# A change to a kernel

A Trainium2 kernel in raw Bass. Each change is traced through the code before it is run; then its result is given, and at the end why.

## The inputs

From the reference program:

~~~python
D_MODEL = 1024
BATCH = 1
SEQ = 256
DEPTH = 1
DEC_BATCH = 8
DEC_SEQ = 1
PAST_LEN = 2048
PAGE_SIZE = 128
HEAD_DIM = 64
N_HEADS = D_MODEL // HEAD_DIM
H_SB = N_HEADS // 2
H_DIL = N_HEADS - H_SB
D_SB = H_SB * HEAD_DIM
D_DIL = H_DIL * HEAD_DIM
ROT_DIM = HEAD_DIM // 4
ROPE_THETA = 500000.0
DILATED_PATTERNS = ((128, 1), (512, 4), (2048, 16))
WIN_MAX = max(w for w, _ in DILATED_PATTERNS)
Q_BLOCK = 128
SB_BIAS_INIT = -6.0
PEER_HEADS = 8
PEER_N_KEYS = 128
PEER_N_EXPERTS = PEER_N_KEYS * PEER_N_KEYS
PEER_D_KEY = 256
PEER_TOPK = 16
TOK_BLOCK = 128
NORM_EPS = 1e-6
kernel_name = "hymba_stickbreak_dilated_peer_step"
_drawn_inputs = setup_inputs
def setup_inputs(seed: int = 0) -> dict:
    key = jax.random.key(seed)
    ks = jax.random.split(key, 24)
    n_pages = PAST_LEN // PAGE_SIZE
    n_used = DEC_BATCH * n_pages
    n_phys = n_used + max(1, n_used // 4)
    buf = min(WIN_MAX, PAST_LEN)
    d_in = 3 * D_SB + 3 * D_DIL
    def nrm(k, shape, scale=1.0):
        return scale * jax.random.normal(k, shape, jnp.float32)
    page_table = jax.random.permutation(ks[0], n_phys)[:n_used].reshape(DEC_BATCH, n_pages).astype(jnp.int32)
    return {
        "x_prompt": nrm(ks[1], (BATCH, SEQ, D_MODEL)),
        "x_sample": nrm(ks[2], (DEC_BATCH, DEC_SEQ, D_MODEL)),
        "cache_sb_k": nrm(ks[3], (DEPTH, n_phys, PAGE_SIZE, H_SB, HEAD_DIM)),
        "cache_sb_v": nrm(ks[4], (DEPTH, n_phys, PAGE_SIZE, H_SB, HEAD_DIM)),
        "cache_dil_k": nrm(ks[5], (DEPTH, DEC_BATCH, buf, H_DIL, HEAD_DIM)),
        "cache_dil_v": nrm(ks[6], (DEPTH, DEC_BATCH, buf, H_DIL, HEAD_DIM)),
        "page_table": page_table,
        "c_prompt": nrm(ks[7], (BATCH, D_MODEL)),
        "c_sample": nrm(ks[8], (DEC_BATCH, D_MODEL)),
        "w_ada": nrm(ks[9], (DEPTH, D_MODEL, 6 * D_MODEL), 0.5 * D_MODEL ** -0.5),
        "b_ada": nrm(ks[10], (DEPTH, 6 * D_MODEL), 0.02),
        "norm_mix": 1.0 + nrm(ks[11], (DEPTH, D_MODEL), 0.02),
        "w_in": nrm(ks[12], (DEPTH, D_MODEL, d_in), D_MODEL ** -0.5),
        "sb_bias": SB_BIAS_INIT + nrm(ks[22], (DEPTH, H_SB), 0.1),
        "norm_out_sb": 1.0 + nrm(ks[13], (DEPTH, D_SB), 0.02),
        "norm_out_dil": 1.0 + nrm(ks[14], (DEPTH, D_DIL), 0.02),
        "w_out": nrm(ks[15], (DEPTH, D_MODEL, D_MODEL), D_MODEL ** -0.5),
        "norm_ffn": 1.0 + nrm(ks[16], (DEPTH, D_MODEL), 0.02),
        "w_peer_q": nrm(ks[17], (DEPTH, D_MODEL, PEER_HEADS * PEER_D_KEY), D_MODEL ** -0.5),
        "peer_sub_keys": nrm(ks[18], (DEPTH, PEER_HEADS, 2, PEER_N_KEYS, PEER_D_KEY // 2), (PEER_D_KEY // 2) ** -0.5),
        "peer_u": nrm(ks[19], (DEPTH, PEER_N_EXPERTS, D_MODEL), D_MODEL ** -0.5),
        "peer_v": nrm(ks[20], (DEPTH, PEER_N_EXPERTS, D_MODEL), PEER_HEADS ** -0.5),
        "norm_final": 1.0 + nrm(ks[21], (D_MODEL,), 0.02),
    }
def setup_inputs(seed=0):
    import zlib
    import numpy as np
    out = dict(_drawn_inputs(seed))
    spreads = {}
    factors = {'norm_mix': 2.949,
     'norm_out_sb': 8.0,
     'norm_out_dil': 8.0,
     'norm_ffn': 7.263,
     'norm_final': 2.753}
    for name, (base, spread) in spreads.items():
        noise = np.random.default_rng([zlib.crc32(name.encode()), seed]).standard_normal(out[name].shape)
        drawn = base * np.exp(spread * noise) if base else spread * noise
        out[name] = __import__('jax').numpy.asarray(drawn.astype(out[name].dtype))
    for name, factor in factors.items():
        out[name] = (out[name] * factor).astype(out[name].dtype)
    return out
~~~

## The kernel

This version passes the check below. Parts that the changes do not touch are left out, as marked.

~~~python
from contextlib import ExitStack
import numpy as np
import concourse.bass as bass
from concourse import mybir
F32 = mybir.dt.float32
I32 = mybir.dt.int32
U32 = mybir.dt.uint32
ALU = mybir.AluOpType
ACT = mybir.ActivationFunctionType
AX = mybir.AxisListType.X
P = 128
D = 1024
KC = D // P
SEQ = 256
NB = 8
NTOK = SEQ + NB
HD = 64
NH = 8
DG = NH * HD
NPG = 16
PAST = NPG * P
WC = 256
WSLOTS = 4
ADA_CH, QKV_CH, OUT_CH, PQ_CH = 6 * D // WC, 6 * DG // WC, D // WC, 2 * D // WC
QA, KA, VA, QB_, KB_, VB_ = (DG * n for n in range(6))
KVP = 2
KVS = 4
CPB = NPG // KVP
TOPK = 16
NKEY = 128
NSLOT = 8
DIL_ROWS = 96
UNITS = 2 * NH + 1
PAIRS = NB * NH
SHIFT1, SCALE1 = 2, 3
GATE1, SHIFT2, SCALE2, GATE2 = range(4)
EPS = 1e-6
SCALE = HD ** -0.5
LOWEST = -3.0e38
MASKED = -1.0e30
_CONST = {}
_at = 0
for _name, _n in (("ident", P), ("tri", P), ("ones", P), ("later", P), ("cnt", 384), ("dbias", 384),
                  ("scnt", 384), ("sbias", 384), ("rope", 48), ("hmask", DG), ("unit8", 64), ("rep8", 64), ("fold8", NB), ("iota", TOPK)):
    _CONST[_name] = (_at, _n)
    _at += _n
NCONST = _at
def constants():
    c = np.zeros((P, NCONST), np.float32)
    def put(name, a):
        at, n = _CONST[name]
        c[:a.shape[0], at:at + n] = a.reshape(a.shape[0], n)
    p, f = np.arange(P)[:, None], np.arange(P)[None, :]
    put("ident", (p == f).astype(np.float32))
    put("tri", (p >= f).astype(np.float32))
    put("ones", np.ones((P, P), np.float32))
    put("later", (p < f).astype(np.float32))
    def count(d):
        d = np.asarray(d)
        return sum(((d >= 0) & (d <= w) & (d % s == 0)).astype(np.float32) for w, s in ((128, 1), (512, 4), (2048, 16)))
    cnt = np.concatenate([count(p - f), count(P + p - f), count(p - f)], 1)
    put("cnt", cnt)
    put("dbias", np.where(cnt > 0, 0.0, MASKED).astype(np.float32))
    far = np.full(P, -1)
    mid, long = far.copy(), far.copy()
    mid[:DIL_ROWS] = 512 - 4 * np.arange(DIL_ROWS)
    mid[DIL_ROWS] = 0
    long[:DIL_ROWS] = 2048 - 16 * np.arange(DIL_ROWS)
    scnt = np.tile(count(np.concatenate([P - np.arange(P), mid, long])), (NB * NH, 1))
    put("scnt", scnt)
    put("sbias", np.where(scnt > 0, 0.0, MASKED).astype(np.float32))
    inv = np.float32(500000.0) ** (-np.arange(8, dtype=np.float32) / np.float32(8))
    pos = np.concatenate([np.arange(SEQ), np.full(P, PAST)]).astype(np.float32)
    ang = (pos[:, None] * inv[None, :]).astype(np.float32)
    rope = np.concatenate([np.cos(ang), np.sin(ang)], 1).reshape(3, P, 16).transpose(1, 0, 2)
    put("rope", np.ascontiguousarray(rope).astype(np.float32))
    put("hmask", (np.arange(NH)[:, None] == (np.arange(DG) // HD)[None, :]).astype(np.float32))
    put("unit8", np.tile(np.eye(8, dtype=np.float32).reshape(1, 64), (P, 1)))
    put("rep8", np.tile(np.eye(NB, dtype=np.float32), (1, NH)))
    put("fold8", np.tile(np.eye(NB, dtype=np.float32), (NH, 1)))
    put("iota", np.tile(np.arange(TOPK, dtype=np.float32), (P, 1)))
    return c
class Count:
    def __init__(self, sem, base=0):
        self.sem, self.base, self.n = sem, base, 0
    def inc(self, instruction):
        instruction.then_inc(self.sem, 1)
        self.n += 1
    def value(self):
        return self.base + self.n
    def wait(self, eng):
        eng.wait_ge(self.sem, self.value())
def build(nc, A):
    ctx = ExitStack()
    with ctx:
        def sb(name, shape, dt=F32):
            return ctx.enter_context(nc.sbuf_tensor(name, shape, dt))
        def sem(name):
            return ctx.enter_context(nc.semaphore(name))
        const = sb("const", [P, NCONST])
        def cst(name):
            at, n = _CONST[name]
            return const[:, at:at + n]
# ... lines 104 to 107 left out
        H = sb("H", [P, 3, D])
        HT = sb("HT", [P, KC * NTOK])
        QKV = sb("QKV", [P, 3, 6 * DG])
        R = sb("R", [P, NSLOT, 2 * D])
        Z = sb("Z", [P, 3, NPG * NB * NH])
# ... lines 113 to 124 left out
        selst = sb("selst", [NH, 2, NB])
        msk = sb("msk", [NH, DG])
        gall = sb("gall", [P, UNITS, TOPK])
        idx = sb("idx", [P, UNITS, TOPK], I32)
        idst = sb("idst", [P, 2, TOPK], I32)
        gst = sb("gst", [P, TOPK])
        dots = sb("dots", [P, TOPK])
        gel = sb("gel", [P, TOPK])
        wgt = sb("wgt", [P, TOPK])
        diag = sb("diag", [P, 4, P])
        hT = HT[:, :].rearrange("p (c n) -> p c n", c=KC)
        Rf = R[:, :, :].rearrange("p s n -> p (s n)")
        W = [R[:, s, :].rearrange("p (c n) -> p c n", c=KC) for s in range(WSLOTS)]
        KV = [Rf[:, WSLOTS * 2048 + s * 1024:WSLOTS * 2048 + (s + 1) * 1024].rearrange("p (g n) -> p g n", g=KVP)
              for s in range(KVS)]
        m_flat = m_all[:, :, :].rearrange("p s n -> p (s n)")
        DK = [m_flat[:, s * 3 * DG:(s + 1) * 3 * DG].rearrange("p (g n) -> p g n", g=3) for s in range(2)]
        subk = R[:, WSLOTS, :].rearrange("p (g n) -> p g n", g=16)
        QB = Rf[:, 6 * 2048:8 * 2048].rearrange("p (b n) -> p b n", b=NB)
        z4 = Z[:, 0, :].rearrange("p (g b h) -> p g b h", g=NPG, b=NB)
        z1, zt, zl = Z[:, 0, :], Z[:, 1, :], Z[:, 2, :]
        cwork = [Z[0:9, n, :] for n in range(3)]
        Hf = H[:, :, :].rearrange("p t n -> p (t n)")
        aw = [Hf[:, n * 768:(n + 1) * 768].rearrange("p (j n) -> p j n", j=2) for n in range(3)]
        stq = Hf[:, 2304:2560].rearrange("p (t n) -> p t n", t=2)
        stk = Hf[:, 2560:2816].rearrange("p (t n) -> p t n", t=2)
        qk = HT[:, 0:512]
        pT = HT[:, 512:1280].rearrange("p (j n) -> p j n", j=2)
        Qf = QKV[:, :, :].rearrange("p t n -> p (t n)")
        S = Qf[:, 0:UNITS * 2 * NKEY].rearrange("p (i c n) -> p i c n", i=UNITS, c=2)
        tw = Qf[:, 6144:9216]
        eq = Z[:, 0, 0:2 * 512].rearrange("p (j n) -> p j n", j=2)
        eqz = Z[:, 1, :]
        sc, rep, cand, crep, oh, oh2 = (tw[:, n * 256:(n + 1) * 256] for n in range(6))
        tsm = tw[:, 1536:2048]
        tv = [tsm[:, 0:16], tsm[:, 16:32]]
        tif = [tsm[:, 32:48], tsm[:, 48:64]]
        cv, ctop_d, ctop_e = tsm[:, 64:80], tsm[:, 80:96], tsm[:, 96:112]
        eidf, row_f, col_f, e1f, e2f = (tsm[:, 112 + 16 * n:128 + 16 * n] for n in range(5))
        tst = tsm[:, 200:204]
        tiu = [sb("tiu0", [P, TOPK], U32), sb("tiu1", [P, TOPK], U32)]
        ciu = sb("ciu", [P, TOPK], U32)
        cint = sb("cint", [P, 2, TOPK], U32)
        ps = ctx.enter_context(nc.psum_tensor("ps", [P, 8, 512], F32))
        names = """c_in x_in small_in w_used sel_ready ada_mm ada_ev bc_mm bc_ev cs_ready cT_mm cT_ev m1_ready
          h_ssq h_rt h_ready hT_mm hT_ev qkv_ev qb_mm qb_ev k_used rot_done new_out kv_out z_l z_abs z_suf
          z_s z_e zz_a dk_used qd_mm qd_ev dT_mm dm_ready de_ready dp_ready dU_mm pd_ev st_ready t_mm t_ev
          sc_mm s_l s_t s_L s_mm s_a s_e s_am o_mm o_ev d_zm d_e d_p d_tr d_pT d_o d_oe ast_ready v_used
          msk_ready oA_mm vd_used pdst_ready mskd_ready oB_mm mg_ready mg_mm mg_ev out_ev m2_ready bc2_mm
          bc2_ev pq_mm pq_ev score_mm score_ev top_done id_st g_st dot_done gel_done w_done diag_done
          e_used ff_ready f_rt y_ready y_out hr_mm hr_ev copied dve act
          kst dst sbs dis tks subk_in z_v topsm tope fin_in""".split()
        s = {n: sem(n) for n in names}
        w_ready = [sem(f"w_ready{n}") for n in range(WSLOTS)]
        k_ready = [sem(f"k_ready{n}") for n in range(KVS)]
        v_ready = [sem(f"v_ready{n}") for n in range(KVS)]
        dk_ready = [sem(f"dk_ready{n}") for n in range(2)]
        dv_ready = [sem(f"dv_ready{n}") for n in range(2)]
        e_ready = [sem(f"e_ready{n}") for n in range(NSLOT)]
        TP = [P, P, NB]
        DILS = ((0, P, bass.ds(PAST - P, P)), (1, DIL_ROWS, bass.ds(PAST - 512, DIL_ROWS, step=4)),
                (2, DIL_ROWS, bass.ds(0, DIL_ROWS, step=16)))
        block = ctx.enter_context(nc.Block())
        wait_value = {eng: eng.alloc_register("wait_value") for eng in (nc.vector, nc.tensor, nc.gpsimd)}
        def wait_apart(eng, semaphore, value):
            if not isinstance(value, int):
                eng.reg_mov(wait_value[eng], value)
                value = wait_value[eng]
            eng.wait_ge(s["c_in"], 64)
            eng.wait_ge(semaphore, value)
        @block.sync
        def _(sp):
            sp.dma_start(const[:, :], A["consts"]).then_inc(s["c_in"], 16)
            sp.dma_start(cwork[0], A["c9"]).then_inc(s["c_in"], 16)
            sp.dma_start(cwork[2], A["norm_mix"].to_broadcast([9, D])).then_inc(s["c_in"], 16)
            sp.dma_start(b24[:, :], A["b_ada"]).then_inc(s["c_in"], 16)
            for t in range(3):
                sp.dma_start(x[0:TP[t], t, :], A["x"][t * P:t * P + TP[t], :]).then_inc(s["x_in"], 16)
            sp.dma_start(nffn[:, :], A["norm_ffn"].to_broadcast([9, D])).then_inc(s["small_in"], 16)
            sp.dma_start(sbb[:, :], A["sb_bias"].to_broadcast([P, NH])).then_inc(s["small_in"], 16)
            sp.dma_start(gcol[:, :], A["g_out"]).then_inc(s["small_in"], 16)
            sp.dma_start(pages[:, :], A["pages"]).then_inc(s["small_in"], 16)
            sp.wait_ge(s["small_in"], 64)
            def page_chunk(b, c, cache, ready, waits):
                for sm, v in waits:
                    sp.wait_ge(sm, v)
                for g in range(KVP):
                    page = sp.value_load(pages[0:1, bass.ds(b * NPG + c * KVP + g, 1)], min_val=0, max_val=159)
                    sp.dma_start(KV[c % KVS][:, g, :],
                                 cache[bass.ds(page, 1)].rearrange("a p n -> (a p) n")).then_inc(ready[c % KVS], 16)
            def copy_window(b):
                for src, dst in ((A["dil_k"], A["dil_k_s"]), (A["dil_v"], A["dil_v_s"])):
                    n = (PAST - 1) * DG // 4
                    for q in range(4):
                        sp.dma_start(dst[bass.ds(b, 1), bass.ds(q * n, n)].rearrange("a (r n) -> (a r) n", r=P),
                                     src[bass.ds(b, 1), bass.ds(DG + q * n, n)].rearrange("a (r n) -> (a r) n", r=P)
                                     ).then_inc(s["copied"], 16)
            for c in range(CPB):
                page_chunk(0, c, A["sb_k"], k_ready, [(s["k_used"], c - KVS + 1)] if c >= KVS else [])
                if c == KVS - 1:
                    with sp.Fori(0, 2) as i:
                        copy_window(i)
            with sp.Fori(1, NB) as b:
                for c in range(CPB):
                    page_chunk(b, c, A["sb_k"], k_ready, [(s["k_used"], b * CPB + (c - KVS + 1))])
            sp.wait_ge(s["rot_done"], 1)
            sp.dma_start(A["dil_k_s"][:, (PAST - 1) * DG:], QKV[0:NB, 2, KB_:KB_ + DG]).then_inc(s["new_out"], 16)
            sp.dma_start(A["dil_v_s"][:, (PAST - 1) * DG:], QKV[0:NB, 2, VB_:VB_ + DG]).then_inc(s["new_out"], 16)
            for name, col in (("sb_k", KA), ("sb_v", VA), ("dil_k", KB_), ("dil_v", VB_)):
                for t in range(2):
                    sp.dma_start(A[name + "_p"][t * P:(t + 1) * P, :], QKV[:, t, col:col + DG]).then_inc(s["kv_out"], 16)
            for name, col in (("sb_k_n", KA), ("sb_v_n", VA)):
                sp.dma_start(A[name], QKV[0:NB, 2, col:col + DG]).then_inc(s["kv_out"], 16)
            sp.wait_ge(s["new_out"], 32)
            sp.wait_ge(s["h_ready"], 3)
            def window_keys(b, slot, src, new, ready, waits):
                for sm, v in waits:
                    sp.wait_ge(sm, v)
                rows = src[bass.ds(b, 1), :].rearrange("a (r n) -> (a r) n", n=DG)
                for g, n, sel in DILS:
                    sp.dma_start(DK[slot][0:n, g, :], rows[sel, :]).then_inc(ready[slot], 16)
                sp.dma_start(DK[slot][DIL_ROWS:DIL_ROWS + 1, 1, :],
                             new[bass.ds(b, 1), (PAST - 1) * DG:]).then_inc(ready[slot], 16)
            def value_pages(b, first=False):
                for c in range(CPB):
                    page_chunk(b, c, A["sb_v"], v_ready,
                               [] if first and c < KVS else [(s["v_used"], b * CPB + (c - KVS + 1))])
            for b in range(2):
                window_keys(b, b, A["dil_k"], A["dil_k_s"], dk_ready, [])
            sp.wait_ge(s["k_used"], NB * CPB)
            value_pages(0, first=True)
            with sp.Fori(1, NB // 2) as i:
                for j in range(2):
                    window_keys(i * 2 + j, j, A["dil_k"], A["dil_k_s"], dk_ready, [(s["dk_used"], i * 2 + (j - 1))])
                    value_pages(i * 2 + (j - 1))
            value_pages(NB - 1)
            for b in range(2):
                window_keys(b, b, A["dil_v"], A["dil_v_s"], dv_ready, [(s["dk_used"], NB)])
            with sp.Fori(1, NB // 2) as i:
                for j in range(2):
                    window_keys(i * 2 + j, j, A["dil_v"], A["dil_v_s"], dv_ready, [(s["vd_used"], i * 2 + (j - 1))])
            with sp.Fori(2, NB) as i:
                copy_window(i)
            sp.wait_ge(s["vd_used"], NB)
            sp.dma_start(subk, A["subk"].rearrange("p (g n) -> p g n", g=16)).then_inc(s["subk_in"], 16)
            sp.wait_ge(s["h_ready"], 6)
            sp.dma_start(m_all[:, SHIFT2, :], A["norm_final"].to_broadcast([P, D])).then_inc(s["fin_in"], 16)
            for n, (t, dst) in enumerate(((0, A["y_p"][0:P, :]), (1, A["y_p"][P:SEQ, :]), (2, A["y_s"]))):
                sp.wait_ge(s["y_ready"], n + 1)
                sp.dma_start(dst, H[0:TP[t], t, :]).then_inc(s["y_out"], 16)
            sp.wait_ge(s["kv_out"], 16 * 10)
            sp.wait_ge(s["copied"], 16 * 8 * NB)
            sp.wait_ge(s["y_out"], 48)
        @block.gpsimd
        def _(pool):
            rounds = (ADA_CH + QKV_CH + OUT_CH + PQ_CH) // WSLOTS
            for k in range(WSLOTS):
                pool.dma_start(R[:, k, :], A["wts"][k]).then_inc(w_ready[k], 16)
            with pool.Fori(1, rounds) as r:
                for k in range(WSLOTS):
                    pool.wait_ge(s["w_used"], r * WSLOTS + (k - WSLOTS + 1))
                    pool.dma_start(R[:, k, :], A["wts"][bass.ds(r * WSLOTS + k, 1)].rearrange("a p n -> (a p) n")
                                   ).then_inc(w_ready[k], 16)
            def head_rows(i, par, first):
                pool.wait_ge(s["top_done"], i + 1)
                pool.tensor_copy(idst[:, par, :], idx[:, bass.ds(i, 1), :].rearrange("p a n -> p (a n)")
                                 ).then_inc(s["id_st"], 1)
                wait_apart(pool, s["id_st"], i + 1)
                for k in range(TOPK):
                    if not (first and k < NSLOT):
                        wait_apart(pool, s["e_used"], i * TOPK + (k - NSLOT + 1))
                    pool.indirect_dma_start(
                        out=R[:, k % NSLOT, :], out_offset=None, in_=A["uv"],
                        in_offset=bass.IndirectOffsetOnAxis(ap=idst[:, par, k:k + 1], axis=0),
                    ).then_inc(e_ready[k % NSLOT], 16)
            head_rows(0, 0, True)
            head_rows(1, 1, False)
            with pool.Fori(1, NH) as i:
                head_rows(i * 2, 0, False)
                head_rows(i * 2 + 1, 1, False)
            pool.wait_ge(s["top_done"], UNITS)
            pool.tensor_copy(idst[:, 0, :], idx[:, UNITS - 1, :]).then_inc(s["id_st"], 1)
            pool.wait_ge(s["id_st"], UNITS)
            for k in range(TOPK):
                pool.wait_ge(s["e_used"], (UNITS - 1) * TOPK + (k - NSLOT + 1))
                pool.indirect_dma_start(
                    out=R[0:PAIRS, k % NSLOT, :], out_offset=None, in_=A["uv"],
                    in_offset=bass.IndirectOffsetOnAxis(ap=idst[0:PAIRS, 0, k:k + 1], axis=0),
                ).then_inc(e_ready[k % NSLOT], 16)
        @block.tensor
        def _(pe):
            def w_round(r, k):
                pe.wait_ge(w_ready[k], r * 16 + 16)
            pe.wait_ge(s["c_in"], 64)
            pe.wait_ge(s["cs_ready"], 1)
            for c in range(KC):
                last = pe.transpose(ps[:, 7, c * 9:(c + 1) * 9], cwork[0][:, c * P:(c + 1) * P], ident[0:9, 0:9])
            last.then_inc(s["cT_mm"], 1)
            pe.wait_ge(s["cT_ev"], 1)
            def ada_chunk(r, first, sel, k, bank):
                w_round(r + first, k)
                pe.wait_ge(s["sel_ready"], (r + sel) * WSLOTS + (k + 1))
                out = ps[0:9, bank + k % 2, 0:WC]
                for c in range(KC):
                    last = pe.matmul(out, cT[:, c, :], W[k][:, c, :], start=(c == 0), stop=False)
                last.then_inc(s["w_used"], 1)
                pe.matmul(out, bsel[:, k % 2, :], b24[:, :], start=False, stop=True).then_inc(s["ada_mm"], 1)
            def spread_rows(order, ready, value, mm, ev):
                pe.wait_ge(ready, value)
                n = 0
                for slot in order:
                    for h in range(2):
                        if n >= 4:
                            pe.wait_ge(ev, n - 3)
                        pe.matmul(ps[:, 4 + n % 4, :], ident[0:9, 8:9].to_broadcast([9, P]),
                                  m_rows[:, slot, h * 512:(h + 1) * 512], start=True, stop=True).then_inc(mm, 1)
                        n += 1
# ... lines 342 to 355 left out
            def project(base, r, k, ev, wait_ev):
                w_round(base // WSLOTS + r, k)
                if wait_ev is not None:
                    pe.wait_ge(ev, wait_ev)
                for t in range(3):
                    out = ps[0:TP[t], 2 * (k % 2) + t // 2, (t % 2) * WC:(t % 2 + 1) * WC]
                    for c in range(KC):
                        last = pe.matmul(out, hT[:, c, t * P:t * P + TP[t]], W[k][:, c, :],
                                         start=(c == 0), stop=(c == KC - 1))
                    if t == 2:
                        last.then_inc(s["w_used"], 1)
            with pe.Fori(0, 2) as r:
                for k in range(WSLOTS):
                    ada_chunk(r, 0, 0, k, 0)
# ... lines 370 to 376 left out
            for b in range(NB):
                if b >= 4:
                    pe.wait_ge(s["qb_ev"], b - 3)
                pe.matmul(ps[:, 4 + b % 4, :], ident[0:NB, b:b + 1].to_broadcast([NB, P]), QKV[0:NB, 2, QA:QA + DG],
                          start=True, stop=True).then_inc(s["qb_mm"], 1)
            with pe.Fori(1, QKV_CH // WSLOTS) as r:
                for k in range(WSLOTS):
                    project(base, r, k, s["qkv_ev"], r * WSLOTS + (k - 1))
            pe.wait_ge(s["qkv_ev"], QKV_CH)
            def turn_pair(i):
                pe.wait_ge(s["st_ready"], i + 1)
                for n, st in enumerate((stq, stk)):
                    for t in range(2):
                        last = pe.transpose(ps[:, 0, (2 * n + t) * P:(2 * n + t + 1) * P], st[:, t, :], ident)
                last.then_inc(s["t_mm"], 1)
                pe.wait_ge(s["t_ev"], i + 1)
            with pe.Fori(0, NH // 2) as g:
# ... lines 394 to 402 left out
                for j in range(2):
                    L = aw[1][:, j, :]
# ... lines 405 to 419 left out
                pe.wait_ge(s["o_ev"], g + 1)
            pe.wait_ge(s["k_used"], NB * CPB)
            pe.wait_ge(s["ada_ev"], ADA_CH)
            for b in range(NB):
# ... lines 424 to 435 left out
            def add_row(bank, j, first):
                return pe.matmul(ps[0:NB, bank, :], selst[:, j, :], msk[:, :], start=first, stop=True,
                                 skip_group_check=True)
            def pages_pv(i, j):
                pe.wait_ge(s["ast_ready"], i + 1)
                for c in range(CPB):
                    pe.wait_ge(v_ready[c % KVS], (i * 2 + (c // KVS + 1)) * 32)
                    for g in range(KVP):
                        last = pe.matmul(ps[0:NH, 6 + j, :], ast[:, j, c * KVP + g, :], KV[c % KVS][:, g, :],
                                         start=(c + g == 0), stop=(c * KVP + g == NPG - 1))
                    last.then_inc(s["v_used"], 1)
            def pages_row(i, j, first=False):
                wait_apart(pe, s["msk_ready"], i + 1)
                add_row(3, j, first).then_inc(s["oA_mm"], 1)
# ... lines 450 to 474 left out
            dilated_pair(0, first=True)
            with pe.Fori(1, NH // 2) as g:
                dilated_pair(g)
            pe.wait_ge(s["dk_used"], NB)
# ... lines 479 to 486 left out
            def window_pv(i, j, value):
                pe.wait_ge(s["pdst_ready"], i + 1)
                pe.wait_ge(dv_ready[j], value)
                for g, n in ((0, P), (1, DIL_ROWS + 1), (2, DIL_ROWS)):
                    last = pe.matmul(ps[0:NH, 6 + j, :], ast[0:n, j, g, :], DK[j][0:n, g, :],
                                     start=(g == 0), stop=(g == 2))
                last.then_inc(s["vd_used"], 1)
            def window_row(i, j, first=False):
                wait_apart(pe, s["mskd_ready"], i + 1)
                add_row(4, j, first).then_inc(s["oB_mm"], 1)
            window_pv(0, 0, 64)
            window_pv(1, 1, 64)
            window_row(0, 0, first=True)
            with pe.Fori(1, NB // 2) as i:
                window_pv(i * 2, 0, i * 64 + 64)
                window_row(i * 2 - 1, 1)
# ... lines 503 to 513 left out
            pe.wait_ge(s["hT_ev"], 10)
            pe.wait_ge(s["subk_in"], 16)
            base = ADA_CH + QKV_CH + OUT_CH
            def query_group(r, k, j, first):
                m = r * 8 + (2 * k + j)
                if j == 0:
                    w_round(base // WSLOTS + r, k)
                if not (first and 2 * k + j < 2):
                    pe.wait_ge(s["pq_ev"], m - 1)
                for c in range(KC):
                    last = pe.matmul(ps[:, j, 0:NTOK], W[k][:, c, j * P:(j + 1) * P], hT[:, c, :],
                                     start=(c == 0), stop=(c == KC - 1))
                last.then_inc(s["w_used"] if j else s["pq_mm"], 1)
            def score_group(r, k, j, first):
                m = r * 8 + (2 * k + j)
                pe.wait_ge(s["pq_ev"], m + 1)
                if not (first and 2 * k + j < 2):
                    pe.wait_ge(s["score_ev"], m - 1)
                for t in range(2):
                    last = pe.matmul(ps[:, 2 + j, t * P:(t + 1) * P], eq[:, j, t * P:(t + 1) * P],
                                     subk[:, bass.ds(m, 1), :].rearrange("p a n -> p (a n)"), start=True, stop=True)
                last.then_inc(s["score_mm"], 1)
            def pq_round(r, first):
                for k in range(WSLOTS):
                    for j in range(2):
                        query_group(r, k, j, first)
                    for j in range(2):
                        score_group(r, k, j, first)
            pq_round(0, True)
            with pe.Fori(1, 2) as r:
                pq_round(r, False)
            pe.wait_ge(s["pq_ev"], 16)
            for j in range(2):
                for h in range(NH):
                    m = 2 * h + j
                    last = pe.matmul(ps[0:PAIRS, 0, j * NKEY:(j + 1) * NKEY], eqz[:, m * PAIRS:(m + 1) * PAIRS],
                                     subk[:, m, :], start=(h == 0), stop=(h == NH - 1))
            last.then_inc(s["score_mm"], 1)
            for q in range(2):
                last = pe.matmul(ps[0:PAIRS, 6 + q, :], cst("rep8")[0:NB, :], H[0:NB, 2, q * 512:(q + 1) * 512],
                                 start=True, stop=True)
            last.then_inc(s["hr_mm"], 1)
            pe.wait_ge(s["hr_ev"], 1)
            pe.wait_ge(s["score_ev"], 17)
            def experts(t, banks):
                for q in range(2):
                    pe.matmul(ps[:, banks + q, :], zeroP, H[:, t, q * 512:(q + 1) * 512], start=True, stop=False,
                              skip_group_check=True)
                with pe.Fori(0, NH) as h:
                    for k in range(TOPK):
                        pe.wait_ge(s["diag_done"], h * TOPK + (t * 128 + k + 1))
                        for q in range(2):
                            last = pe.matmul(ps[:, banks + q, :], diag[:, k % 4, :],
                                             R[:, k % NSLOT, D + q * 512:D + (q + 1) * 512],
                                             start=False, stop=False, skip_group_check=True)
                        last.then_inc(s["e_used"], 1)
            zeroP = tw[:, 2048:2048 + P]
            pe.wait_ge(s["z_v"], 1)
            experts(0, 4)
            experts(1, 6)
            for k in range(TOPK):
                pe.wait_ge(s["diag_done"], (UNITS - 1) * TOPK + k + 1)
                for q in range(2):
                    last = pe.matmul(ps[0:NB, q, :], diag[0:PAIRS, k % 4, 0:NB],
                                     R[0:PAIRS, k % NSLOT, D + q * 512:D + (q + 1) * 512],
                                     start=(k == 0), stop=(k == TOPK - 1))
                last.then_inc(s["e_used"], 1)
        @block.scalar
        def _(act):
# ... lines 583 to 587 left out
            def stage_sel(a, k):
                act.activation(bsel[:, k % 2, :], ident[0:ADA_CH, bass.ds(a, 1)].to_broadcast([ADA_CH, 9]), ACT.Copy
                               ).then_inc(s["sel_ready"], 1)
            def ada_ev(r, sel, k, slot, bank):
                a = (r + sel) * WSLOTS + k
                act.wait_ge(s["ada_mm"], a + 1)
                act.activation(m_rows[:, bass.ds(slot, 1), k * WC:(k + 1) * WC].rearrange("p a n -> p (a n)"),
                               ps[0:9, bank + k % 2, 0:WC], ACT.Copy).then_inc(s["ada_ev"], 1)
                stage_sel(a + 2, k)
            stage_sel(0, 0)
            stage_sel(1, 1)
            with act.Fori(0, 2) as r:
                for k in range(WSLOTS):
                    ada_ev(r, 0, k, r + SHIFT1, 0)
            def spread_ev(order, mm, ev):
                for n, slot in enumerate(q for q in order for _ in range(2)):
                    act.wait_ge(mm, n + 1)
                    act.activation(m_all[:, slot, (n % 2) * 512:(n % 2 + 1) * 512], ps[:, 4 + n % 4, :], ACT.Copy
                                   ).then_inc(ev, 1)
# ... lines 607 to 609 left out
            def turn_ev(n0, mm, ev):
                for n in range(5):
                    act.wait_ge(mm, n0 + n + 1)
                    if n < 4:
                        t, half = divmod(n, 2)
                        act.activation(hT[:, 4 * half:4 * half + 4, t * P:(t + 1) * P],
                                       ps[:, n, :].rearrange("p (c n) -> p c n", c=4), ACT.Copy).then_inc(ev, 1)
                    else:
                        act.activation(hT[:, :, SEQ:NTOK], ps[:, 4, 0:64].rearrange("p (c n) -> p c n", c=KC), ACT.Copy
                                       ).then_inc(ev, 1)
            turn_ev(0, s["hT_mm"], s["hT_ev"])
            def qkv_ev(r, k):
                n = r * WSLOTS + k
                act.wait_ge(s["w_used"], n + (8 + 1))
                act.activation(QKV[:, 0:2, bass.ds(n * WC, WC)],
                               ps[:, 2 * (k % 2), :].rearrange("p (t n) -> p t n", t=2), ACT.Copy)
                act.activation(QKV[0:NB, 2, bass.ds(n * WC, WC)], ps[0:NB, 2 * (k % 2) + 1, 0:WC], ACT.Copy
                               ).then_inc(s["qkv_ev"], 1)
            for k in range(WSLOTS):
                qkv_ev(0, k)
            def queries_ev(mm, ev):
                for b in range(NB):
                    act.wait_ge(mm, b + 1)
                    act.activation(QB[:, b, :], ps[:, 4 + b % 4, :], ACT.Copy).then_inc(ev, 1)
            queries_ev(s["qb_mm"], s["qb_ev"])
            with act.Fori(1, QKV_CH // WSLOTS) as r:
                for k in range(WSLOTS):
                    qkv_ev(r, k)
            def stage_pair(i, g, colq, colk):
                act.activation(stq, QKV[:, 0:2, bass.ds(colq + g * P, P)], ACT.Copy)
                act.activation(stk, QKV[:, 0:2, bass.ds(colk + g * P, P)], ACT.Copy).then_inc(s["st_ready"], 1)
                act.wait_ge(s["t_mm"], i + 1)
                act.activation(qk, ps[:, 0, :], ACT.Copy).then_inc(s["t_ev"], 1)
            act.wait_ge(s["rot_done"], 1)
            with act.Fori(0, NH // 2) as g:
                stage_pair(g, g, QA, KA)
                act.wait_ge(s["s_l"], g * 2 + 2)
# ... lines 647 to 667 left out
            act.activation(z1, z1, ACT.Exp).then_inc(s["zz_a"], 1)
            def stage_b(i, j, first, src, ready, used):
                if not first:
                    act.wait_ge(used, i - 1)
                act.activation(ast[:, j, 0:src.shape[1], :], src[:, :, bass.ds(i * NH, NH)], ACT.Copy)
                act.activation(selst[:, j, :], cst("unit8")[0:NH, bass.ds(i * NB, NB)], ACT.Copy).then_inc(ready, 1)
            zsrc = Z[:, 0, :].rearrange("p (g n) -> p g n", g=NPG)
            act.wait_ge(s["zz_a"], 1)
            def dilated_pair(g, first=False):
                stage_pair(g + 4, g, QB_, KB_)
                for j in range(2):
                    stage_b(g * 2 + j, j, first, zsrc, s["ast_ready"], s["oA_mm"])
                act.wait_ge(s["d_zm"], g + 1)
                for j in range(2):
                    for n, c in enumerate((slice(0, 128), slice(128, 384))):
                        last = act.activation(aw[0][:, j, c], aw[0][:, j, c], ACT.Exp,
                                              bias=stat[:, 20 + 2 * j + n:21 + 2 * j + n], scale=SCALE)
                last.then_inc(s["d_e"], 1)
                act.wait_ge(s["d_tr"], g + 1)
                act.activation(pT, ps[:, 1:3, 0:384], ACT.Copy).then_inc(s["d_pT"], 1)
            dilated_pair(0, first=True)
            with act.Fori(1, NH // 2) as g:
                dilated_pair(g)
            act.wait_ge(s["dm_ready"], 1)
# ... lines 692 to 697 left out
            stage_b(1, 1, True, pd[:, :, :], s["pdst_ready"], s["oB_mm"])
            with act.Fori(1, NB // 2) as i:
                for j in range(2):
                    stage_b(i * 2 + j, j, False, pd[:, :, :], s["pdst_ready"], s["oB_mm"])
            spread_ev((GATE1, SHIFT2, SCALE2, GATE2), s["bc2_mm"], s["bc2_ev"])
            act.wait_ge(s["ff_ready"], 1)
            act.activation(stat[:, 4:10], stat[:, 10:16], ACT.Sqrt).then_inc(s["f_rt"], 1)
            act.wait_ge(s["h_ssq"], 2)
            act.activation(stat[:, 4:7], stat[:, 0:3], ACT.Sqrt).then_inc(s["h_rt"], 1)
            turn_ev(5, s["hT_mm"], s["hT_ev"])
            def pq_ev(r, k, first):
                for j in range(2):
# ... lines 710 to 712 left out
                    else:
                        act.wait_ge(s["w_used"], r * 4 + (ADA_CH + QKV_CH + OUT_CH + k + 1))
                    if not (first and k == 0):
                        act.wait_ge(s["score_mm"], m - 1)
                    act.activation(eqz[:, bass.ds(r * (4 * (2 * PAIRS + NB)) + (k * (2 * PAIRS + NB) + j * PAIRS), NB)],
# ... lines 718 to 727 left out
            for k in range(WSLOTS):
                pq_ev(0, k, True)
            with act.Fori(1, 2) as r:
                for k in range(WSLOTS):
                    pq_ev(r, k, False)
            act.wait_ge(s["score_mm"], 17)
            act.activation(S[0:PAIRS, UNITS - 1, :, :], ps[0:PAIRS, 0, 0:2 * NKEY].rearrange("p (c n) -> p c n", c=2),
                           ACT.Copy).then_inc(s["score_ev"], 1)
            act.wait_ge(s["hr_mm"], 1)
            act.activation(H[0:PAIRS, 2, :].rearrange("p (a n) -> p a n", a=2), ps[0:PAIRS, 6:8, :], ACT.Copy
                           ).then_inc(s["hr_ev"], 1)
            def top_exp(i):
                act.wait_ge(s["topsm"], i + 1)
                act.activation(ctop_e, ctop_d, ACT.Exp).then_inc(s["tope"], 1)
# ... lines 742 to 757 left out
            def head_weights(i, first=False, top=None, decode=False):
                for k in weights(i):
                    if not (first and k < 4):
                        act.wait_ge(s["e_used"], i * TOPK + (k - 3))
                    if decode:
                        act.activation(diag[0:PAIRS, k % 4, 0:NB], cst("fold8")[0:PAIRS, :], ACT.Copy,
                                       scale=wgt[0:PAIRS, k:k + 1]).then_inc(s["diag_done"], 1)
                    else:
                        act.activation(diag[:, k % 4, :], ident, ACT.Copy, scale=wgt[:, k:k + 1]
                                       ).then_inc(s["diag_done"], 1)
                    if top is not None and k == 13:
                        top_exp(top)
            def final_root(t):
                act.wait_ge(s["ff_ready"], t + 2)
                act.activation(stat[0:TP[t], 17:18], stat[0:TP[t], 16:17], ACT.Sqrt).then_inc(s["f_rt"], 1)
            top_exp(0)
            top_exp(1)
            head_weights(0, first=True, top=2)
            with act.Fori(1, NH) as h:
                head_weights(h, top=h + 2)
            final_root(0)
            with act.Fori(0, NH - 1) as h:
                head_weights(h + 8, top=h + 10)
            head_weights(2 * NH - 1)
# ... lines 782 to 785 left out
        def _(dve):
            ch = Count(s["dve"])
            def step(ins):
                ch.inc(ins)
                ch.wait(dve)
# ... lines 791 to 798 left out
            def sums(n):
                for t in range(3):
                    last = dve.tensor_tensor_reduce(H[0:TP[t], t, :], x[0:TP[t], t, :], x[0:TP[t], t, :], 1.0, 0.0,
                                                    ALU.mult, ALU.add, stat[0:TP[t], t:t + 1])
                step(last)
                dve.tensor_scalar(stat[:, 0:3], stat[:, 0:3], 1.0 / D, EPS, ALU.mult, ALU.add).then_inc(s["h_ssq"], 1)
                dve.wait_ge(s["h_rt"], n)
                step(dve.reciprocal(stat[:, 0:3], stat[:, 4:7]))
            def modulate(scale, shift):
                for t in range(3):
                    n = TP[t]
                    a, b = (m_all[:, scale, :], m_all[:, shift, :]) if t < 2 else (m_rows[0:NB, scale, :], m_rows[0:NB, shift, :])
                    step(dve.scalar_tensor_tensor(H[0:n, t, :], x[0:n, t, :], stat[0:n, t:t + 1], a, ALU.mult, ALU.mult))
                    dve.tensor_tensor(H[0:n, t, :], H[0:n, t, :], b, ALU.add).then_inc(s["h_ready"], 1)
# ... lines 813 to 820 left out
            def page_scores(b, chunks):
                kc = Count(s["kst"], b * CPB + chunks[0])
                for c in chunks:
                    dve.wait_ge(k_ready[c % KVS], b * 64 + 32 * (c // KVS + 1))
                    kv = KV[c % KVS]
                    q = QB[:, bass.ds(b, 1), :].to_broadcast([P, KVP, DG])
                    kc.inc(dve.tensor_tensor(kv, kv, q, ALU.mult))
                    kc.wait(dve)
                    dve.tensor_reduce(z4[:, c * KVP:(c + 1) * KVP, bass.ds(b, 1), :].rearrange("p g a h -> p g (a h)"),
                                      kv.rearrange("p g (h d) -> p g h d", h=NH), AX, ALU.add).then_inc(s["k_used"], 1)
            with dve.Fori(0, NB // 2) as b:
                page_scores(b, range(CPB))
            dve.wait_ge(s["qkv_ev"], QKV_CH)
            for t in range(3):
# ... lines 835 to 846 left out
            def both(a):
                return a.rearrange("p j (n k) -> p j n k", n=3)[:, :, bass.ds(0, 2, step=2), :]
            lat = later.rearrange("p (a b k) -> p a b k", a=1, b=1).to_broadcast([P, 2, 2, P])
            with dve.Fori(0, NH // 2) as g:
                dve.wait_ge(s["sc_mm"], g + 1)
                for j in range(2):
# ... lines 853 to 871 left out
                dve.tensor_copy(QKV[:, 0:2, bass.ds(QA + g * P, P)], ps[:, 5, 0:256].rearrange("p (t n) -> p t n", t=2)
                                ).then_inc(s["o_ev"], 1)
            dve.wait_ge(s["k_used"], NB * CPB)
            dve.wait_ge(s["small_in"], 64)
            zv = z1.rearrange("p (n h) -> p n h", h=NH)
# ... lines 877 to 892 left out
            def window_scores(g, j):
                dve.wait_ge(dk_ready[j], g * 64 + 64)
                kv = DK[j]
                kc = Count(s["dst"], g * 2 + j)
                kc.inc(dve.tensor_tensor(kv, kv, QB[:, bass.ds(g * 2 + j, 1), :].to_broadcast([P, 3, DG]), ALU.mult))
                kc.wait(dve)
                dve.tensor_reduce(zd[:, :, bass.ds(g * (2 * NH) + j * NH, NH)],
                                  kv.rearrange("p g (h d) -> p g h d", h=NH), AX, ALU.add).then_inc(s["dk_used"], 1)
            def block_rows(i, j, first, mm, per, ready, used):
                dve.wait_ge(mm, i * per + per)
                if not first:
                    dve.wait_ge(used, i)
                dve.tensor_tensor(msk[:, :], ps[0:NH, 6 + j, :], cst("hmask")[0:NH, :], ALU.mult).then_inc(ready, 1)
            def page_rows(i, j, first=False):
                block_rows(i, j, first, s["v_used"], CPB, s["msk_ready"], s["oA_mm"])
            def dilated_pair(g, first=False):
                window_scores(g, 0)
# ... lines 910 to 922 left out
                for j in range(2):
                    for n, cc in enumerate((slice(0, 128), slice(128, 384))):
                        last = dve.tensor_tensor_reduce(aw[0][:, j, cc], aw[0][:, j, cc], cst("cnt")[:, cc], 1.0, 0.0,
                                                        ALU.mult, ALU.add, stat[:, 24 + 2 * j + n:25 + 2 * j + n])
# ... lines 927 to 941 left out
            dilated_pair(0, first=True)
            with dve.Fori(1, NH // 2) as g:
                dilated_pair(g)
            dve.wait_ge(s["dT_mm"], 1)
# ... lines 946 to 953 left out
            dve.wait_ge(s["oA_mm"], NB)
            window_args = (s["vd_used"], 1, s["mskd_ready"], s["oB_mm"])
            block_rows(0, 0, True, *window_args)
            block_rows(1, 1, False, *window_args)
            with dve.Fori(1, NB // 2) as i:
                for j in range(2):
                    block_rows(i * 2 + j, j, False, *window_args)
# ... lines 961 to 974 left out
            step(last)
            dve.tensor_scalar(stat[:, 10:16], stat[:, 10:16], 1.0 / DG, EPS, ALU.mult, ALU.add).then_inc(s["ff_ready"], 1)
            dve.wait_ge(s["f_rt"], 1)
            step(dve.reciprocal(stat[:, 10:16], stat[:, 4:10]))
            for t in range(3):
# ... lines 980 to 1016 left out
            def top16(tk, vals, where, row, spare):
                wait_apart(dve, tk.sem, tk.value())
                tk.inc(dve.max(vals[:, 0:8], row))
                wait_apart(dve, tk.sem, tk.value())
                dve.max_index(where[:, 0:8], vals[:, 0:8], row)
                tk.inc(dve.match_replace(spare, vals[:, 0:8], row, LOWEST))
                wait_apart(dve, tk.sem, tk.value())
                tk.inc(dve.max(vals[:, 8:16], spare))
                wait_apart(dve, tk.sem, tk.value())
                tk.inc(dve.max_index(where[:, 8:16], vals[:, 8:16], spare))
            def grid(a):
                return a.rearrange("p (k j) -> p k j", k=TOPK)
            def along(a, dim):
                if dim == 1:
                    return a.rearrange("p (k j) -> p k j", j=1).to_broadcast([P, TOPK, TOPK])
                return a.rearrange("p (k j) -> p k j", k=1).to_broadcast([P, TOPK, TOPK])
            TOPSTEPS = 22
# ... lines 1034 to 1077 left out
            def dot_rows(i, t, n=P, choosing=()):
                parts = iter(choosing)
                for k in range(TOPK):
                    dve.wait_ge(e_ready[k % NSLOT], i * 32 + 16 * (k // NSLOT + 1))
                    u = R[0:n, k % NSLOT, 0:D]
                    dve.tensor_tensor_reduce(u, u, H[0:n, t, :], 1.0, 0.0, ALU.mult, ALU.add, dots[0:n, k:k + 1]
                                             ).then_inc(s["dot_done"], 1)
                    if k % 4 == 3:
                        next(parts, None)
            def finish(t, bank, acc, value, gate):
# ... lines 1088 to 1096 left out
                dve.tensor_scalar(stat[0:n, 16:17], stat[0:n, 18:19], 1.0 / D, EPS, ALU.mult, ALU.add
                                  ).then_inc(s["ff_ready"], 1)
                dve.wait_ge(s["f_rt"], t + 2)
                step(dve.reciprocal(stat[0:n, 19:20], stat[0:n, 17:18]))
                dve.scalar_tensor_tensor(H[0:n, t, :], x[0:n, t, :], stat[0:n, 19:20], m_all[0:n, SHIFT2, :], ALU.mult, ALU.mult
                                         ).then_inc(s["y_ready"], 1)
            dve.wait_ge(s["score_ev"], 17)
            for i in range(2):
                for _ in choose(i):
                    pass
            with dve.Fori(0, NH) as h:
                dot_rows(h, 0, choosing=choose(h + 2))
            finish(0, 4, s["e_used"], NH * TOPK, m_all[:, GATE2, :])
            with dve.Fori(0, NH - 1) as h:
                dot_rows(h + 8, 1, choosing=choose(h + 10))
            dot_rows(2 * NH - 1, 1)
            dve.wait_ge(s["hr_ev"], 1)
            dot_rows(2 * NH, 2, n=PAIRS)
            finish(1, 6, s["e_used"], 2 * NH * TOPK, m_all[:, GATE2, :])
            finish(2, 0, s["e_used"], UNITS * TOPK, m_rows[0:NB, GATE2, :])
_OUTS = [("y_p", (SEQ, D), (1, SEQ, D)), ("y_s", (NB, D), (NB, 1, D)),
         ("sb_k_p", (SEQ, DG), (1, 1, SEQ, NH, HD)), ("sb_v_p", (SEQ, DG), (1, 1, SEQ, NH, HD)),
         ("dil_k_p", (SEQ, DG), (1, 1, SEQ, NH, HD)), ("dil_v_p", (SEQ, DG), (1, 1, SEQ, NH, HD)),
         ("sb_k_n", (NB, DG), (1, NB, 1, NH, HD)), ("sb_v_n", (NB, DG), (1, NB, 1, NH, HD)),
         ("dil_k_s", (NB, PAST * DG), (1, NB, PAST, NH, HD)), ("dil_v_s", (NB, PAST * DG), (1, NB, PAST, NH, HD))]
def kernel(**inputs):
    import concourse.bacc as _bacc
    from concourse.bass_utils import run_bass_kernel_spmd as _run
    a = {k: np.asarray(v) for k, v in inputs.items()}
    def chunks(w):
        return w.reshape(KC, P, -1, WC).transpose(2, 1, 0, 3).reshape(-1, P, KC * WC)
    arrays = {
# ... lines 1129 to 1138 left out
        "wts": np.concatenate([chunks(w) for w in (a["w_ada"][0][:, :2 * D], a["w_in"][0], a["w_ada"][0][:, 2 * D:],
                                                   a["w_out"][0], a["w_peer_q"][0])], 0),
        "subk": a["peer_sub_keys"].reshape(16, NKEY, P).transpose(2, 0, 1).reshape(P, 16 * NKEY),
        "sb_k": a["cache_sb_k"].reshape(-1, P, DG),
        "sb_v": a["cache_sb_v"].reshape(-1, P, DG),
        "dil_k": a["cache_dil_k"].reshape(NB, PAST * DG),
        "dil_v": a["cache_dil_v"].reshape(NB, PAST * DG),
        "uv": np.concatenate([a["peer_u"][0], a["peer_v"][0]], -1),
    }
    arrays = {k: np.ascontiguousarray(v) for k, v in arrays.items()}
    nc = _bacc.Bacc("TRN2", target_bir_lowering=False, num_devices=1)
    A = {k: nc.dram_tensor("in_" + k, v.shape, mybir.dt.from_np(v.dtype), kind="ExternalInput").ap()
         for k, v in arrays.items()}
    for name, shape, _ in _OUTS:
        A[name] = nc.dram_tensor("out_" + name, shape, F32, kind="ExternalOutput").ap()
# ... lines 1154 to 1157 left out
~~~

## The check

Each version is built for the chip and then run in the instruction-level simulator with its race detector on. The run must end, and the outputs must be finite and agree with the reference within bounds. A version can fail by a data race, a semaphore race, a deadlock, NaN or inf, wrong values, a read of memory that it has not written, or a refusal by the build. The simulator fills memory that was never written with NaN and refuses most reads of bytes that still belong to an earlier tile.

## Change 1, to the kernel above

~~~diff
--- before.py
+++ after.py
@@ -34,6 +34,7 @@
 PAIRS = NB * NH
 SHIFT1, SCALE1 = 2, 3
 GATE1, SHIFT2, SCALE2, GATE2 = range(4)
+EARLY_COPIES = 2
 EPS = 1e-6
 SCALE = HD ** -0.5
 LOWEST = -3.0e38
@@ -213,16 +214,18 @@
                     sp.dma_start(KV[c % KVS][:, g, :],
                                  cache[bass.ds(page, 1)].rearrange("a p n -> (a p) n")).then_inc(ready[c % KVS], 16)
             def copy_window(b):
-                for src, dst in ((A["dil_k"], A["dil_k_s"]), (A["dil_v"], A["dil_v_s"])):
+                for m, (src, dst) in enumerate(((A["dil_k"], A["dil_k_s"]), (A["dil_v"], A["dil_v_s"]))):
                     n = (PAST - 1) * DG // 4
                     for q in range(4):
+                        if not (isinstance(b, int) and b * 8 + m * 4 + q < 2):
+                            sp.wait_ge(s["copied"], b * 128 + 16 * (m * 4 + q - 1))
                         sp.dma_start(dst[bass.ds(b, 1), bass.ds(q * n, n)].rearrange("a (r n) -> (a r) n", r=P),
                                      src[bass.ds(b, 1), bass.ds(DG + q * n, n)].rearrange("a (r n) -> (a r) n", r=P)
                                      ).then_inc(s["copied"], 16)
             for c in range(CPB):
                 page_chunk(0, c, A["sb_k"], k_ready, [(s["k_used"], c - KVS + 1)] if c >= KVS else [])
                 if c == KVS - 1:
-                    with sp.Fori(0, 2) as i:
+                    for i in range(EARLY_COPIES):
                         copy_window(i)
             with sp.Fori(1, NB) as b:
                 for c in range(CPB):
@@ -263,10 +266,10 @@
             with sp.Fori(1, NB // 2) as i:
                 for j in range(2):
                     window_keys(i * 2 + j, j, A["dil_v"], A["dil_v_s"], dv_ready, [(s["vd_used"], i * 2 + (j - 1))])
-            with sp.Fori(2, NB) as i:
+            sp.wait_ge(s["v_used"], NB * CPB)
+            sp.dma_start(subk, A["subk"].rearrange("p (g n) -> p g n", g=16)).then_inc(s["subk_in"], 16)
+            with sp.Fori(EARLY_COPIES, NB) as i:
                 copy_window(i)
-            sp.wait_ge(s["vd_used"], NB)
-            sp.dma_start(subk, A["subk"].rearrange("p (g n) -> p g n", g=16)).then_inc(s["subk_in"], 16)
             sp.wait_ge(s["h_ready"], 6)
             sp.dma_start(m_all[:, SHIFT2, :], A["norm_final"].to_broadcast([P, D])).then_inc(s["fin_in"], 16)
             for n, (t, dst) in enumerate(((0, A["y_p"][0:P, :]), (1, A["y_p"][P:SEQ, :]), (2, A["y_s"]))):
~~~

### Trace

1. The hunks, in order.
   - A constant `EARLY_COPIES = 2` is added.
   - `copy_window` enumerates its two (src, dst) pairs. Before every copy but the first two it waits on `s["copied"]` for `b * 128 + 16 * (m * 4 + q - 1)`. It touches DRAM `dil_k`, `dil_v`, `dil_k_s`, `dil_v_s` and the one semaphore `copied`.
   - The early `sp.Fori(0, 2)` becomes a Python loop.
   - The `subk` load moves ahead of the late copies. Its wait changes from `vd_used >= NB` to `v_used >= NB * CPB`. It touches R slot 4 and `subk_in`.
   - The late loop starts from `EARLY_COPIES`, still 2.

2. Names and counts. `EARLY_COPIES` is a module integer defined before `build`. The Python loop passes b = 0 and 1, and `bass.ds(b, 1)` takes plain integers in `window_keys(b, b, ...)` too. Copies are 8 per b: 16 early, 48 late, 64 in total, so the closing `sp.wait_ge(s["copied"], 16 * 8 * NB)` asks for 1024 and gets exactly that.

3. Wait values by hand, with d = 8b + 4m + q and wait 16(d - 1).
   - d = 0 and 1: `b * 8 + m * 4 + q < 2` holds, so no wait.
   - d = 2: wait 16, with two copies issued, which can supply 32.
   - d = 8 (b = 1, m = 0, q = 0): 128 - 16 = 112, with 8 issued.
   - d = 16 (first late trip, b = 2): 240, with 16 issued giving 256.
   - d = 63: 7 * 128 + 16 * 6 = 992, with 63 issued giving 1008.
   
   In the late loop b is a loop value, so `isinstance(b, int)` is false and the wait is always emitted. Every value is reachable from copies already issued, so none of these waits can block for ever.

4. Does `subk` overwrite live bytes? It is R slot 4, floats 8192 to 10239 of `Rf`. KV slots 0 and 1 start at 4 * 2048 and 4 * 2048 + 1024, so they are exactly these bytes. The last KV loads are `value_pages(NB - 1)`, issued earlier on the same queue. PE waits for `v_ready` before each read and `v_used` rises once per chunk: 8 batches of 8 chunks give 64. The new wait is `NB * CPB` = 64, so all those loads have landed and been read. DVE's key products in KV were closed earlier by `sp.wait_ge(s["k_used"], NB * CPB)`. Weights use slots 0 to 3 and `QB` uses slots 6 and 7. The window values in DK lie in `m_all`, outside R.

5. Who needed the removed `vd_used >= NB`? The next write by SP into `m_all` is `norm_final` into SHIFT2, which still waits for `h_ready >= 6`. DVE reaches that point after `block_rows`, which waits `vd_used` for all eight windows. The removed wait therefore survives transitively for DK. PE reads `subk` after `subk_in >= 16`, a total with one producer.

6. DRAM overlap: copies write elements 0 to (PAST - 1) * DG of a batch row, while `new_out` writes and the `new` reads start at (PAST - 1) * DG. These are disjoint, and the four quarters tile the range without overlap. No data race arises here.

7. What can satisfy the new waits? All 64 copies increment the same semaphore with `.then_inc(s["copied"], 16)`. At d = 2, copies 0 and 1 are both in flight, with nothing between their issues, and the wait asks for 16. Is it certain that copy 0 gives those 16? The Trainium skill's DMA page says that the sixteen +1 writes come from engines that finish independently, that completion is not FIFO per issuing engine, and that two DMAs in flight on one semaphore can let a wait pass before the earlier has landed. So 16 may be copy 1 alone, or a mix of both. The intention "copy d - 2 is finished" is not what the count proves.

8. Does an intervening wait repair it? At d = 3 the wait is 32, with copies 0, 1, 2 issued giving up to 48; any mixture of two copies' increments meets it. The pattern repeats at 112 of 128, 240 of 256 and 992 of 1008. One copy's worth is always outstanding beyond the threshold.

9. Comparison with the printed waits on DMA semaphores: `k_ready` asks 32 per slot refill and the next refill waits for `k_used`; `dk_ready` asks 64 per slot; `new_out`, `small_in` and `kv_out` ask for everything issued. None of these is partial. The old `copied` was only waited on at its full total, so the new form is unlike them.

10. Weighing: no bytes depend on the intermediate waits, so values would stay right. The moved `subk` load is closed by `v_used` reaching 64. What remains is the throttle: from d = 2 on, different increments of two unordered DMAs can meet one wait. The detector should meet it while SP issues the early copies, on every schedule that leaves two in flight. The forecast is a semaphore race, with some doubt about whether the detector treats copies on one queue as ordered.

Verdict before the run: it fails with a semaphore race (chance of passing: 14 in 100).

### Result

The version failed with a semaphore race.

~~~text
SemaphoreRace: SP (I-179) waits for semaphore $193 copied >= 16, which can be met by SP (I-176) (incremented it to 16) and also by SP (I-177) (incremented it to 32): on hardware the wait may pass after either.
~~~

## Trying a fix

Step 7 found it: semaphore $193 `copied` reaches 16 after I-176 and 32 after I-177, both in flight before the third copy's wait. Each wait must need every increment issued on its semaphore; one semaphore per parity of `q` supplies this and keeps two copies in flight.

~~~diff
--- before.py
+++ after.py
@@ -174,5 +174,5 @@
           msk_ready oA_mm vd_used pdst_ready mskd_ready oB_mm mg_ready mg_mm mg_ev out_ev m2_ready bc2_mm
           bc2_ev pq_mm pq_ev score_mm score_ev top_done id_st g_st dot_done gel_done w_done diag_done
-          e_used ff_ready f_rt y_ready y_out hr_mm hr_ev copied dve act
+          e_used ff_ready f_rt y_ready y_out hr_mm hr_ev copied0 copied1 dve act
           kst dst sbs dis tks subk_in z_v topsm tope fin_in""".split()
         s = {n: sem(n) for n in names}
@@ -218,9 +218,10 @@
                     n = (PAST - 1) * DG // 4
                     for q in range(4):
+                        copied = s[f"copied{q % 2}"]
                         if not (isinstance(b, int) and b * 8 + m * 4 + q < 2):
-                            sp.wait_ge(s["copied"], b * 128 + 16 * (m * 4 + q - 1))
+                            sp.wait_ge(copied, b * 64 + 16 * (m * 2 + q // 2))
                         sp.dma_start(dst[bass.ds(b, 1), bass.ds(q * n, n)].rearrange("a (r n) -> (a r) n", r=P),
                                      src[bass.ds(b, 1), bass.ds(DG + q * n, n)].rearrange("a (r n) -> (a r) n", r=P)
-                                     ).then_inc(s["copied"], 16)
+                                     ).then_inc(copied, 16)
             for c in range(CPB):
                 page_chunk(0, c, A["sb_k"], k_ready, [(s["k_used"], c - KVS + 1)] if c >= KVS else [])
@@ -277,5 +278,6 @@
                 sp.dma_start(dst, H[0:TP[t], t, :]).then_inc(s["y_out"], 16)
             sp.wait_ge(s["kv_out"], 16 * 10)
-            sp.wait_ge(s["copied"], 16 * 8 * NB)
+            for n in range(2):
+                sp.wait_ge(s[f"copied{n}"], 16 * 4 * NB)
             sp.wait_ge(s["y_out"], 48)
         @block.gpsimd
~~~

Before each copy, its parity's semaphore has been given exactly `b * 64 + 16 * (m * 2 + q // 2)` by issued copies, so the wait needs all of them and the next increment follows it. Values run from 16 at the third copy to 496 at the last pair, and each total is 512. The new risks are one more semaphore, a use of `copied` in left-out lines, and a fault hidden behind the first, perhaps at the moved `subk` load. All look small. Chance of passing: 88 in 100.

The patched version passed the check.

The run confirms that the two-semaphore form passes the check; the patched version was not run on a chip. It cures the fault: at most one copy per semaphore is in flight, two in all, and the change's parts all stay. "Each wait must need every increment issued on its semaphore" is too wide: an increment ordered after the counted ones may be left out; these copies are not so ordered.

## Why change 1 failed

The deciding rule comes from the message, that a wait must not be able to pass after either one of two unordered increments, and from the Trainium skill's DMA page on two DMAs in flight that share a semaphore. Before the change the only printed wait on `copied` was the closing one, `16 * 8 * NB`, the total of all 64 copies.

On a chip the wait could pass early, but the quarters are disjoint and the closing wait asks for the full 1024, so only the throttle would loosen; no output depends on it (not run).

The trace in hindsight. Step 7 decided it, and step 8's pattern recounts correctly: 112 of 128, 240 of 256, 992 of 1008. Step 5 leans on the place of left-out DVE lines between `block_rows` and the second set of `h_ready` increments. The result settles step 10's doubt: the detector does not treat the increments on `copied` of two copies issued on one queue, with no wait between them, as ordered. The patched version keeps the moved `subk` load with its `v_used` wait and passes, in agreement with step 4.

To carry over. When a change adds a wait on a DMA semaphore below the total already issued on it, count how many DMAs can be in flight at that point. If more than one can supply the missing count, the wait does not show that the earlier one finished; one semaphore per in-flight slot, waited at its full issued count, does.
